# A change to a kernel

A Trainium2 kernel in Tile. Each change is traced through the code before it is run; then its result is given, and at the end why.

## The reference

~~~python
import numpy as np
def setup_inputs():
    batch, heads, seq_q, seq_k = 16, 8, 256, 256
    return {
        "x": np.random.randn(batch, heads, seq_q, seq_k).astype(np.float32),
        "lengths": np.random.randint(seq_k // 2, seq_k, size=batch).astype(np.int32),
    }
def reference(x: np.ndarray, lengths: np.ndarray) -> np.ndarray:
    batch, heads, seq_q, seq_k = x.shape
    result = np.zeros_like(x)
    for b in range(batch):
        length = lengths[b]
        masked = x[b, :, :, :length].copy()
        masked = masked - np.max(masked, axis=-1, keepdims=True)
        exp_masked = np.exp(masked)
        result[b, :, :, :length] = exp_masked / np.sum(exp_masked, axis=-1, keepdims=True)
    return result.astype(np.float32)
import numpy as _np_drawn
_drawn = setup_inputs
def setup_inputs():
    _np_drawn.random.seed(256373062)
    return _drawn()
~~~

## The kernel

This version passes the check below.

~~~python
from contextlib import ExitStack
import concourse.bass as bass
import concourse.tile as tile
from concourse import bass_utils, mybir
from concourse._compat import with_exitstack
F32 = mybir.dt.float32
BF16 = mybir.dt.bfloat16
I32 = mybir.dt.int32
ALU = mybir.AluOpType
AX = mybir.AxisListType.X
EXP = mybir.ActivationFunctionType.Exp
DVE = mybir.EngineType.DVE
ACT = mybir.EngineType.Activation
POOL = mybir.EngineType.Pool
@with_exitstack
def kernel_body(
    ctx: ExitStack,
    tc: tile.TileContext,
    x: bass.AP,
    lengths: bass.AP,
    out: bass.AP,
):
    nc = tc.nc
    P = nc.NUM_PARTITIONS
    batch, heads, seq_q, seq_k = x.shape
    rows = heads * seq_q
    assert rows % P == 0
    nt = rows // P
    half = nt // 2
    quarter = nt // 4
    lump = quarter
    x_f = x.rearrange("b h q k -> b (h q) k").rearrange("b (p t) k -> b p t k", p=P)
    out_f = out.rearrange("b h q k -> b (h q) k").rearrange("b (p t) k -> b p t k", p=P)
    slots = 8
    ahead = 4
    assert ahead == 4 and slots == 8 and batch == 16
    def batch_of(pos):
        return pos + 1 if pos < ahead - 1 else {ahead - 1: 15, 15: 0}.get(pos, pos)
    widths = list(range(160, 248, 8))
    low = widths[0]
    mid = seq_k // 2
    big = 1.0e30
    def parts(b):
        if b == 0:
            cuts = [0, 2, quarter, half, nt]
        elif b < 6:
            cuts = [0, half, half + quarter, nt]
        elif b < 13 or b == batch - 1:
            cuts = [0, half, nt]
        else:
            cuts = [0, nt]
        return [slice(i, j) for i, j in zip(cuts, cuts[1:])]
    pool = ctx.enter_context(tc.tile_pool(name="all", bufs=1))
    psum = ctx.enter_context(tc.tile_pool(name="psum", bufs=1, space=bass.MemoryType.PSUM))
    xt = pool.tile([P, slots, nt, seq_k], F32, name="xt")
    word64 = pool.tile([1, batch], mybir.dt.int64, name="word64")
    word = word64.bitcast(I32)
    len_b = pool.tile([1, batch], BF16, name="len_b")
    ones = pool.tile([1, P], BF16, name="ones")
    len_f = psum.tile([P, batch], F32, name="len_f")
    len_s = pool.tile([P, batch], F32, name="len_s")
    iota_i = pool.tile([P, seq_k], I32, name="iota_i")
    down = pool.tile([P, seq_k], F32, name="down")
    row_sum = pool.tile([P, slots, nt], F32, name="row_sum")
    inv_sum = pool.tile([P, batch, nt], F32, name="inv_sum")
    warm = pool.tile([P, 1], F32, name="warm")
    seed = pool.tile([1, 2], F32, name="seed")
    sum_low, sum_high = 1.0e-15, 1.0e30
    ones_c = pool.tile([P, 1], BF16, name="ones_c")
    ends = pool.tile([P, 3], F32, name="ends")
    bad = pool.tile([P, 3], BF16, name="bad")
    count = psum.tile([1, 3], F32, name="count")
    redo = pool.tile([1, 1], F32, name="redo")
    redo_bits = redo.bitcast(I32)
    neg_max = pool.tile([P, nt], F32, name="neg_max")
    sum_g = pool.tile([P, nt], F32, name="sum_g")
    inv_g = pool.tile([P, nt], F32, name="inv_g")
    sem = lambda n: ctx.enter_context(nc.semaphore(n))
    late = 13
    s_st = [sem("s_st0"), sem("s_st1")]
    s_late = sem("s_late")
    s_last = sem("s_last")
    n_st = [64 * (len(range(par, late, 2)) + 2) for par in range(2)]
    with tc.tile_critical(sync_engine=POOL, no_gpsimd_drain=True):
        s_word = sem("s_word")
        s_ones = sem("s_ones")
        s_lenb = sem("s_lenb")
        s_lenf = sem("s_lenf")
        s_ld = [sem(f"s_ld{k}") for k in range(3)]
        s_sw = [sem("s_sw0"), sem("s_sw1")]
        s_iota = sem("s_iota")
        s_fill = sem("s_fill")
        s_v = sem("s_v")
        s_min = sem("s_min")
        s_lump = sem("s_lump")
        s_exp = [sem("s_exp0"), sem("s_exp1")]
        s_out = sem("s_out")
        s_bad = sem("s_bad")
        s_count = sem("s_count")
        s_redo = sem("s_redo")
        g_ld = sem("g_ld")
        g_v = sem("g_v")
        g_exp = sem("g_exp")
        g_out = sem("g_out")
        g_st = sem("g_st")
        def length(engine, at):
            return nc.values_load(
                at,
                engines=[engine],
                skip_runtime_bounds_check_because="compared with constants, never an address",
            )
        nc.scalar.dma_start(out=word64, in_=lengths[None, :]).then_inc(s_word, 16)
        for h in range(2):
            s = slice(h * half, (h + 1) * half)
            nc.sync.dma_start(out=xt[:, 0, s], in_=x_f[batch_of(0), :, s]).then_inc(s_ld[h], 16)
        for b in range(batch):
            s_b = s_st[b % 2] if b < late else s_late if b < batch - 1 else s_last
            for s in parts(b):
                nc.sync.wait_ge(s_out, 2 * b + (s.stop - 1) // half + 1)
                if b == 0 and s.start == 2:
                    nc.sync.wait_ge(s_min, 3)
                if 2 <= b < late and s.start == 0:
                    nc.sync.wait_ge(s_b, 64 * (b // 2 + 2))
                nc.sync.dma_start(
                    out=out_f[batch_of(b), :, s, :], in_=xt[:, b % slots, s, :]
                ).then_inc(s_b, 16 * (1 if b == 0 else (s.stop - s.start) // quarter))
        for par in range(2):
            nc.sync.wait_ge(s_st[par], n_st[par])
        nc.sync.wait_ge(s_late, 64 * (batch - 1 - late))
        def pick(v, b, slot, par, ws, landed):
            if len(ws) == 1:
                w = ws[0]
                nc.gpsimd.wait_ge(s_sw[par], landed)
                nc.gpsimd.dma_start(
                    out=xt[:, slot, :, :w], in_=x_n[:, b, :, :w]
                ).then_inc(s_sw[par], 16)
                return
            m = (len(ws) - 1) // 2
            with nc.gpsimd.If(v <= ws[m]):
                pick(v, b, slot, par, ws[: m + 1], landed)
            with nc.gpsimd.Else():
                pick(v, b, slot, par, ws[m + 1 :], landed)
        x_n = x_f.rearrange("b p t c -> p b t c")
        x_g = x_f.rearrange("b p t c -> p b (t c)")
        o_g = out_f.rearrange("b p t c -> p b (t c)")
        nc.gpsimd.iota(
            iota_i, pattern=[[1, seq_k]], base=0, channel_multiplier=0
        ).then_inc(s_iota, 1)
        nc.gpsimd.memset(ones, 1.0).then_inc(s_ones, 1)
        nc.gpsimd.memset(ones_c, 1.0).then_inc(s_ones, 1)
        for par in range(2):
            nc.gpsimd.memset(seed[:, par : par + 1], 0.0).then_inc(s_st[par], 128)
        nc.gpsimd.wait_ge(s_v, 2)
        def fill(b):
            nc.gpsimd.memset(xt[:, b, :, low:], 0.0).then_inc(s_fill, 1)
        fill(ahead)
        for b in range(1, ahead):
            nc.gpsimd.dma_start(out=xt[:, b], in_=x_f[batch_of(b)]).then_inc(
                s_sw[b - 1] if b < 3 else s_ld[2], 16
            )
        nc.gpsimd.wait_ge(s_word, 16)
        for b in range(ahead + 1, slots):
            fill(b)
        nc.gpsimd.wait_ge(s_fill, slots - ahead)
        with nc.Fori(16, 16 * (batch // 2 - 1), 16, engines=[POOL]) as landed:
            for par in range(2):
                n = landed // 8 + (ahead - 2 + par)
                b = n % 15 if par == 1 else n
                nc.gpsimd.wait_ge(s_st[par], 4 * landed)
                v_len = length(POOL, word[0:1, bass.ds(2 * b, 1)])
                pick(v_len, bass.ds(b, 1), bass.ds(n % slots, 1), par, widths + [seq_k], landed)
        nc.tensor.wait_ge(s_ones, 2)
        nc.tensor.wait_ge(s_lenb, 1)
        nc.tensor.matmul(len_f, lhsT=ones, rhs=len_b, start=True, stop=True).then_inc(s_lenf, 1)
        nc.tensor.wait_ge(s_bad, 3)
        nc.tensor.matmul(count, lhsT=ones_c, rhs=bad, start=True, stop=True).then_inc(s_count, 1)
        v = 0
        def step(ins):
            nonlocal v
            v += 1
            ins.then_inc(s_v, 1)
        nc.vector.wait_ge(s_iota, 1)
        step(
            nc.vector.tensor_scalar(
                out=down, in0=iota_i, scalar1=0.5, scalar2=-big, op0=ALU.add, op1=ALU.mult
            )
        )
        nc.vector.wait_ge(s_word, 16)
        nc.vector.tensor_copy(out=len_b, in_=word[:, ::2]).then_inc(s_lenb, 1)
        nc.vector.wait_ge(s_lenf, 1)
        step(
            nc.vector.tensor_scalar(
                out=len_s, in0=len_f, scalar1=big, scalar2=None, op0=ALU.mult
            )
        )
        nc.vector.wait_ge(s_v, v)
        def clip(b, s, lo, hi):
            t = xt[:, b % slots, s, lo:hi]
            return nc.vector.scalar_tensor_tensor(
                out=t,
                in0=down[:, None, lo:hi].to_broadcast([P, s.stop - s.start, hi - lo]),
                scalar=len_s[:, batch_of(b) : batch_of(b) + 1],
                in1=t,
                op0=ALU.add,
                op1=ALU.min,
            )
        def mask(b, s):
            if b == 0:
                nc.vector.wait_ge(s_ld[s.start // half], 16)
            elif b == ahead - 1:
                nc.vector.wait_ge(s_ld[2], 16)
            else:
                par = (b - 1 if b < ahead else b) % 2
                nc.vector.wait_ge(s_sw[par], 16 * max(b // 2, 1))
            clip(b, s, mid, seq_k).then_inc(s_min, 1)
        def total(b):
            nc.vector.wait_ge(s_lump, b + 1)
            nc.vector.tensor_reduce(
                out=row_sum[:, b % slots, :lump],
                in_=xt[:, b % slots, :lump, :],
                op=ALU.add,
                axis=AX,
            ).then_inc(s_exp[0], 1)
        def divide(b, h):
            s = slice(h * half, (h + 1) * half)
            nc.vector.wait_ge(s_exp[h], (2 - h) * (b + 1))
            step(nc.vector.reciprocal(out=inv_sum[:, b, s], in_=row_sum[:, b % slots, s]))
            nc.vector.wait_ge(s_v, v)
            t = xt[:, b % slots, s, :]
            nc.vector.tensor_tensor(
                out=t,
                in0=t,
                in1=inv_sum[:, b, s, None].to_broadcast([P, half, seq_k]),
                op=ALU.mult,
            ).then_inc(s_out, 1)
        mask(0, slice(0, half))
        mask(0, slice(half, nt))
        total(0)
        for b in range(batch):
            first = b != 1
            if first:
                divide(b, 0)
            if b + 1 < batch:
                mask(b + 1, slice(0, nt))
            if not first:
                divide(b, 0)
            divide(b, 1)
            if b + 1 < batch:
                total(b + 1)
        invs = inv_sum.rearrange("p b t -> p (b t)")
        checks = (
            (invs, ALU.max, 1.0 / sum_low, ALU.is_gt),
            (invs, ALU.min, 1.0 / sum_high, ALU.is_lt),
            (len_s, ALU.min, mid * big, ALU.is_lt),
        )
        for k, (values, op, _, _) in enumerate(checks):
            step(nc.vector.tensor_reduce(out=ends[:, k : k + 1], in_=values, op=op, axis=AX))
        nc.vector.wait_ge(s_v, v)
        for k, (_, _, edge, op) in enumerate(checks):
            nc.vector.tensor_scalar(
                out=bad[:, k : k + 1],
                in0=ends[:, k : k + 1],
                scalar1=edge,
                scalar2=None,
                op0=op,
            ).then_inc(s_bad, 1)
        nc.vector.wait_ge(s_count, 1)
        nc.vector.tensor_reduce(out=redo, in_=count, op=ALU.add, axis=AX).then_inc(s_redo, 1)
        g_t = xt[:, 0]
        nc.vector.wait_ge(s_redo, 1)
        v_redo = length(DVE, redo_bits[0:1, 0:1])
        with nc.vector.If(v_redo < 1):
            pass
        with nc.vector.Else():
            with nc.Fori(0, batch, 1, engines=[DVE]) as i:
                nc.vector.wait_ge(g_ld, 16 * i + 16)
                nc.vector.scalar_tensor_tensor(
                    out=g_t,
                    in0=down[:, None, :].to_broadcast([P, nt, seq_k]),
                    scalar=len_s[:, bass.ds(i, 1)],
                    in1=g_t,
                    op0=ALU.add,
                    op1=ALU.min,
                ).then_inc(g_v, 1)
                nc.vector.wait_ge(g_v, 3 * i + 1)
                nc.vector.tensor_reduce(
                    out=neg_max, in_=g_t, op=ALU.max, axis=AX, negate=True
                ).then_inc(g_v, 1)
                nc.vector.wait_ge(g_exp, nt * i + nt)
                nc.vector.reciprocal(out=inv_g, in_=sum_g).then_inc(g_v, 1)
                nc.vector.wait_ge(g_v, 3 * i + 3)
                nc.vector.tensor_tensor(
                    out=g_t,
                    in0=g_t,
                    in1=inv_g[:, :, None].to_broadcast([P, nt, seq_k]),
                    op=ALU.mult,
                ).then_inc(g_out, 1)
        nc.scalar.activation(out=warm, in_=nc.const_aps.tensor(0.0, (P, 1), F32), func=EXP)
        with nc.Fori(0, batch // slots, 1, engines=[ACT]) as turn:
            for slot in range(slots):
                for h in range(2):
                    if slot == 0:
                        nc.scalar.wait_ge(s_min, (slots + 1 - h) * turn + (h + 1))
                    elif h == 0:
                        nc.scalar.wait_ge(s_min, slots * turn + (slot + 2))
                    if h == 0:
                        e = xt[:, slot, :lump, :]
                        nc.scalar.activation(out=e, in_=e, func=EXP).then_inc(s_lump, 1)
                    for j in range(h * half + lump * (1 - h), (h + 1) * half):
                        e = xt[:, slot, j, :]
                        ins = nc.scalar.activation(
                            out=e, in_=e, func=EXP, accum_out=row_sum[:, slot, j : j + 1]
                        )
                    ins.then_inc(s_exp[h], 1)
        nc.scalar.wait_ge(s_redo, 1)
        a_redo = length(ACT, redo_bits[0:1, 0:1])
        with nc.scalar.If(a_redo >= 1):
            for par in range(2):
                nc.scalar.wait_ge(s_st[par], n_st[par])
            nc.scalar.wait_ge(s_late, 64 * (batch - 1 - late))
            nc.scalar.wait_ge(s_last, 64)
            with nc.Fori(0, batch, 1, engines=[ACT]) as i:
                nc.scalar.dma_start(out=g_t, in_=x_g[:, bass.ds(i, 1)]).then_inc(g_ld, 16)
                nc.scalar.wait_ge(g_v, 3 * i + 2)
                with nc.Fori(0, nt, 1, engines=[ACT]) as t:
                    e = g_t[:, bass.ds(t, 1), :]
                    nc.scalar.activation(
                        out=e,
                        in_=e,
                        func=EXP,
                        bias=neg_max[:, bass.ds(t, 1)],
                        accum_out=sum_g[:, bass.ds(t, 1)],
                    ).then_inc(g_exp, 1)
                nc.scalar.wait_ge(g_out, i + 1)
                nc.scalar.dma_start(out=o_g[:, bass.ds(i, 1)], in_=g_t).then_inc(g_st, 16)
                nc.scalar.wait_ge(g_st, 16 * i + 16)
    tc.strict_bb_all_engine_barrier()
    with tc.tile_critical(no_gpsimd_drain=True):
        nc.sync.wait_ge(s_last, 64)
_INS = ['x', 'lengths']
_OUTS = [((16, 8, 256, 256), 'float32')]
def kernel(**inputs):
    import numpy as _np
    import concourse.bacc as _bacc
    import concourse.tile as _tile
    from concourse import mybir as _mybir
    from concourse.bass_utils import run_bass_kernel_spmd as _run
    nc = _bacc.Bacc("TRN2", target_bir_lowering=False, num_devices=1)
    arrays, args = {}, []
    for name in _INS:
        a = _np.ascontiguousarray(inputs[name])
        if a.dtype.kind in "iu":
            a = a.astype(_np.int64)
        arrays[f"in_{name}_dram"] = a
        args.append(nc.dram_tensor(f"in_{name}_dram", a.shape, _mybir.dt.from_np(a.dtype), kind="ExternalInput").ap())
    for i, (shape, dtype) in enumerate(_OUTS):
        dt = _mybir.dt.from_np(_np.dtype(dtype))
        args.append(nc.dram_tensor(f"out_{i}_dram", shape, dt, kind="ExternalOutput").ap())
    with _tile.TileContext(nc) as tc:
        kernel_body(tc, *args)
    r = _run(nc, [arrays], core_ids=[0])
    got = tuple(r.results[0][f"out_{i}_dram"] for i in range(len(_OUTS)))
    return got[0]
~~~

## The check

Each version is built for the chip and then run in the instruction-level simulator with its race detector on. The run must end, and the outputs must be finite and agree with the reference within bounds. A version can fail by a data race, a semaphore race, a deadlock, NaN or inf, wrong values, a read of memory that it has not written, or a refusal by the build. The simulator fills memory that was never written with NaN and refuses most reads of bytes that still belong to an earlier tile. Tile gives a tile its slot at its first write; tiles of one tag take their slots in the order in which the code first writes them, while other ready work may be reordered; a deadlock over slots is found when the kernel is built.

## Change 1, to the kernel above

~~~diff
--- before.py
+++ after.py
@@ -335,7 +335,7 @@
                 nc.scalar.dma_start(out=o_g[:, bass.ds(i, 1)], in_=g_t).then_inc(g_st, 16)
                 nc.scalar.wait_ge(g_st, 16 * i + 16)
     tc.strict_bb_all_engine_barrier()
-    with tc.tile_critical(no_gpsimd_drain=True):
+    with tc.tile_critical(sync_engine=ACT, no_gpsimd_drain=True):
         nc.sync.wait_ge(s_last, 64)
 _INS = ['x', 'lengths']
 _OUTS = [((16, 8, 256, 256), 'float32')]
~~~

### Trace

1. The diff has one hunk. The last critical section changes from `tc.tile_critical(no_gpsimd_drain=True)` to `tc.tile_critical(sync_engine=ACT, no_gpsimd_drain=True)`. It touches no buffer, PSUM bank, tag, shape or index. The only semaphore in that section is `s_last`, in `nc.sync.wait_ge(s_last, 64)`.

2. Is the name legal? `ACT = mybir.EngineType.Activation` is bound at the top of the file and is already used in `engines=[ACT]`. The keyword `sync_engine` is already accepted in `tc.tile_critical(sync_engine=POOL, no_gpsimd_drain=True)`, with a value of the same enum. No name or keyword error follows.

3. Does the body of the section move to another engine? The line inside is still `nc.sync.wait_ge(s_last, 64)`, which names its queue explicitly, so SP still does the wait. The argument can only alter which engine carries the section's entry and exit synchronisation, though by the Tile page waits can pass too early if it names an engine that is neither SP nor in the body. How those instructions are emitted, and what the default engine was, is not in the printed lines.

4. Can the wait be met? `s_last` is chosen when `b == batch - 1`, that is b = 15. There `parts(15)` gives cuts [0, half, nt] with nt = 2048/128 = 16, half = 8 and quarter = 4. The two stores add 16 * (8 // 4) = 32 each, total 64. The wait for 64 therefore needs both stores in full. The increments are multiples of 16, and no partial sum of the two reaches 64 early: if one store is whole (32) and the other partial, the value stays below 64.

5. Does anything else wait on or change `s_last`? ACT has `nc.scalar.wait_ge(s_last, 64)` inside `nc.scalar.If(a_redo >= 1)`. It is a second reader of the same monotone count and clears nothing. The semaphore comes from `ctx.enter_context`, so it outlives both sections inside `kernel_body`. No printed line clears it between the stores and the last wait.

6. Could ACT be stuck when asked to synchronise the second section? Its stream in the first section is the EXP loop of two turns over eight slots, then `nc.scalar.wait_ge(s_redo, 1)`, then the redo branch. On turn 0, slot 0, h = 0 it waits for `s_min` at 1, and h = 1 waits for 2. On turn 1 those are 9*1+1 = 10 and 8*1+2 = 10. Slot 7 of turn 1 waits for 8+9 = 17. DVE posts two masks for b = 0 and one for each of 15 further batches, 17 in all. `s_redo` gets its 1 from DVE after `s_count`. ACT thus ends its part.

7. Is a cycle possible between ACT and SP across the sections? Before the second section stands `tc.strict_bb_all_engine_barrier()`, which every engine passes after its first section. SP's own tail there waits on `s_st` and `s_late`, all met by stores already issued; both b = 15 stores are issued earlier in its loop too. After the barrier SP waits only for DMAs in flight, which need nothing from ACT. If ACT awaits SP's finish, SP still finishes; if SP awaits a go from ACT, ACT has no work left that waits on SP.

8. In the redo branch, does a late ACT action meet the new role? With lengths from 128 to 255, `len_s` is at least mid*big, subject to the fp32 rounding that the passing comparison also sees. ACT's path before the barrier is unchanged by the hunk in either branch, and its own stores there are waited for by `nc.scalar.wait_ge(g_st, 16 * i + 16)`.

9. Could the output be read before the last store lands? SP's wait on `s_last` remains in the program, so the kernel cannot end its SP stream until both stores are complete. Handing entry and exit to ACT does not remove that instruction.

10. Might the build refuse a sync engine that has no instruction in the body? In the first section POOL does have work; in the second ACT has none. The printed lines contain no such restriction, and nothing settles it. The Trainium skill does not say. This stays the residual risk, with a semaphore check at section exit behind it.

11. Weighing: no data access moved, counts are unchanged, and no cycle is visible. The riskiest point is ACT synchronising a section whose only instruction is on SP; `nc.sync.wait_ge(s_last, 64)`, still on SP after the barrier, closes completion of the output. A pass is expected.

Verdict before the run: it passes the check (chance of passing: 84 in 100).

### Result

The version passed the check.

## Why change 1 passed

A near version deadlocked:

~~~text
DeadlockException: Deadlock detected!
  line 358, in kernel: with _tile.TileContext(nc) as tc:
~~~

From that version to this one:

~~~diff
--- before.py
+++ after.py
@@ -336,5 +336,6 @@
                 nc.scalar.wait_ge(g_st, 16 * i + 16)
     tc.strict_bb_all_engine_barrier()
-    nc.sync.wait_ge(s_last, 64)
+    with tc.tile_critical(sync_engine=ACT, no_gpsimd_drain=True):
+        nc.sync.wait_ge(s_last, 64)
 _INS = ['x', 'lengths']
 _OUTS = [((16, 8, 256, 256), 'float32')]
~~~

The edit names ACT as the engine that synchronises the last critical section and leaves its one instruction, `nc.sync.wait_ge(s_last, 64)`, on SP. The count is met: for b = 15, `parts` gives two stores of 16 * (8 // 4) = 32 each, 64 in all. SP issues both before the barrier, so nothing left on ACT is needed to reach 64.

The fragile place is the wrapper. In the near version the same wait stands bare after `tc.strict_bb_all_engine_barrier()`, with the same stores and count, and the build reports `DeadlockException` at `with _tile.TileContext(nc) as tc:`, where scheduling is done on exit. Between the two versions only `with tc.tile_critical(sync_engine=ACT, no_gpsimd_drain=True):` and the indentation differ, so the wrapper prevents that failure. The message names no instruction. Likely the bare wait is scheduled as an ordinary instruction, while `s_last` is incremented by hand inside the earlier critical section, which Tile does not count.

The rule that decides comes from the two results: a bare hand-written wait on a semaphore that is incremented by hand inside an earlier critical section can deadlock the build, and placing the wait inside a critical section prevents that here. The change keeps it there.

On a chip. No chip run of this version is shown, and a pass in the simulator leaves that open.

The trace in hindsight. Steps 4 and 7 decided it: 2 * 32 = 64 from stores already issued, and no remaining ACT work that SP needs. One clause of step 7 is false: SP's waits on `s_st` are not all met by stores, since `n_st` is 576 and 512 and 128 of each comes from POOL's `seed` memsets. Those memsets stand before any wait on POOL, so the step's conclusion holds. Recounted and right: the `s_min` thresholds 1, 2, 10, 10 and 17, and 2 + 15 = 17 masks. Step 3's "can only alter which engine carries the section's entry and exit synchronisation" and step 10 rested on builder code that is not printed; the pass settles step 10's doubt about the build. The trace never asked what the critical section does for the wait, which the near version shows to be the real risk. ACT's list in step 6 leaves out its `lengths` DMA and the `warm` activation, neither of which waits.

To carry over. When a change edits a Tile critical section around a manual semaphore wait, check that the wait stays inside it and that its count is reached by work issued earlier. Here the version with the bare wait deadlocked at the build.
